# A change to a kernel

A Trainium2 kernel in raw Bass. Each change is traced through the code before it is run; then its result is given, and at the end why.

## The inputs

From the reference program:

~~~python
D_MODEL = 1024
BATCH = 1
SEQ = 256
DEPTH = 1
MEM_LEN = 256
HEAD_DIM = 128
ATTN_HEADS = 6
ATTN_KV_HEADS = 2
ATTN_GROUP = ATTN_HEADS // ATTN_KV_HEADS
WINDOW = 128
BLOCK = 128
ROPE_DIM = HEAD_DIM // 4
ROPE_THETA = 500000.0
LRU_WIDTH = 768
LRU_BLOCKS = 6
LRU_BLOCK_W = LRU_WIDTH // LRU_BLOCKS
CONV_WIDTH = 4
CONV_LEFT = CONV_WIDTH // 2
LRU_C = 8.0
MEM_HEADS = 4
N_BRANCH = 3
PEER_HEADS = 8
PEER_KEYS = 128
PEER_EXPERTS = PEER_KEYS * PEER_KEYS
PEER_QDIM = 256
PEER_HALF = PEER_QDIM // 2
PEER_TOPK = 16
PEER_CHUNK = 128
EPS = 1e-6
NEG_INF = -1e30
ATTN_Q_W = ATTN_HEADS * HEAD_DIM
ATTN_KV_W = ATTN_KV_HEADS * HEAD_DIM
MEM_Q_W = MEM_HEADS * HEAD_DIM
GATE_W = N_BRANCH * D_MODEL
IN_W = ATTN_Q_W + 2 * ATTN_KV_W + 2 * LRU_WIDTH + MEM_Q_W + GATE_W
DEPTH_2 = 2
MIX_WIDTH = 512
N_BRANCH_2 = 4
RET_HEADS = 4
RET_DK = MIX_WIDTH // RET_HEADS
RET_DV = MIX_WIDTH // RET_HEADS
RET_CHUNK = 128
ROPE_BASE = 10000.0
CONV_CH = MIX_WIDTH
CONV_WIDTH_2 = 31
SWA_HEADS = 8
def setup_inputs(seed=0):
    out = dict(first_inputs(seed))
    for name, value in second_inputs(seed + 1).items():
        if name != "x":
            out[name + "_2"] = value
    return out
def setup_inputs(seed=0):
    import zlib
    import numpy as np
    out = dict(_drawn_inputs(seed))
    spreads = {}
    factors = {'attn_sink': 8.0, 'lru_br': 2.734, 'swa_sinks_2': 2.986, 'g_mem': 2.724, 'lru_bi': 2.96}
    for name, (base, spread) in spreads.items():
        noise = np.random.default_rng([zlib.crc32(name.encode()), seed]).standard_normal(out[name].shape)
        drawn = base * np.exp(spread * noise) if base else spread * noise
        out[name] = __import__('jax').numpy.asarray(drawn.astype(out[name].dtype))
    for name, factor in factors.items():
        out[name] = (out[name] * factor).astype(out[name].dtype)
    return out
~~~

## The kernel

This version passes the check below. Parts that the changes do not touch are left out, as marked.

~~~python
import numpy as np
import concourse.bass as bass
from concourse import mybir
ALU = mybir.AluOpType
ACT = mybir.ActivationFunctionType
AXIS_X = mybir.AxisListType.X
F32 = mybir.dt.float32
F32R = mybir.dt.float32r
U32 = mybir.dt.uint32
I32 = mybir.dt.int32
P = 128
TOKENS, D = 256, 1024
TILES = TOKENS // P
KD = D // P
# ... lines 15 to 21 left out
ROPE_DIM, ROPE_THETA = 32, 500000.0
WINDOW = 128
PEER_HEADS, KEYS, TOPK = 8, 128, 16
# ... lines 25 to 34 left out
BRANCH_ORDER = (0, 1, 3, 2)
# ... lines 36 to 74 left out
def shape_constants():
# ... lines 76 to 80 left out
    half = ROPE_DIM // 2
# ... lines 82 to 117 left out
LAYER_CONSTS = ("ret_cos", "ret_sin", "swap2", "decay", "tril", "half_ones")
BIAS_CONSTS = ("bucket", "outside")
def pack(c, names):
    return np.concatenate([c[n] for n in names], axis=1)
# ... lines 122 to 131 stand in the diff
    def __init__(self, hi, lo):
        self.hi, self.lo = hi, lo
    def at(self, f):
        return Pair(f(self.hi), f(self.lo))
class Rounds:
    def __init__(self, k):
        self.k, self.unit, self.stages = k, 0, set()
    def reached(self, key, i):
        return self.unit > self.k.place_of[key, i]
    def run(self, main, sides):
        sides = list(sides)
        for _ in main:
            for s in list(sides):
                if next(s, "end") == "end":
                    sides.remove(s)
        for s in sides:
            for _ in s:
                pass
# ... lines 150 to 152 left out
def pipeline(generators, distance=2):
    waiting, live, rounds = list(generators), [], 0
    while waiting or live:
        if waiting and rounds % distance == 0:
# ... lines 157 to 164 left out
        self.e, self.sem, self.count = engine, k.sem(name), 0
    def then(self, instruction):
        self.count += 1
        instruction.then_inc(self.sem, 1)
        self.e.wait_ge(self.sem, self.count)
class Kernel:
    def __init__(self, nc, dram, out):
        self.nc, self.dram, self.out = nc, dram, out
        self.sems, self.names, self.address = {}, 0, {}
        self.top = (nc.sbuf_base + 63) // 64 * 64
        self.end = nc.sbuf_usable_end
        self.bank = [nc.alloc_psum_tensor(f"stream_bank{i}", [P, 512], F32) for i in range(STREAM_BANKS)]
        self.bank += [nc.alloc_psum_tensor(f"side_bank{i}", [P, 512], F32) for i in range(5)]
        self.free = [self.sem(f"bank_free{i}") for i in range(8)]
        self.uses, self.over, self.bank_of = [0] * 8, {}, {}
# ... lines 180 to 182 left out
        self.tiles()
    def sem(self, name):
        if name not in self.sems:
            self.sems[name] = self.nc.alloc_semaphore(name)
# ... lines 187 to 199 stand in the diff
    def width(self, n):
        return self.plan[n][1].shape[-1]
    def place(self, name, shape, dtype=F32, at=None):
        size = 4 * int(np.prod(shape[1:]))
        size = (size + 31) // 32 * 32
        if at is None:
            at = self.top
            self.top += size
        assert at + size <= self.end, (name, at + size - self.end)
        self.names += 1
        t = self.nc.alloc_sbuf_tensor_at(f"{name}_{self.names}", list(shape), dtype, offset=at)
        self.address[t.name] = at
        return t
    def addr(self, t):
        return self.address[t.name]
    def pair(self, name, shape, at=None):
# ... lines 216 to 232 left out
        self.cols = self.place("cols", [P, COLS_N])
        self.base = base = self.place("base_consts", [P, 2 * P + 1])
        self.ident, self.iota, self.inv_freq = base[:, 0:P], base[:, P:2 * P], base[:, 2 * P:2 * P + 1]
# ... lines 236 to 238 left out
        self.X = self.place("X", [P, TILES, D])
# ... lines 240 to 247 left out
    def mixer_tiles(self, phase):
        self.top = phase
# ... lines 250 to 261 left out
        self.gates = self.place("gates", [P, 24, TOKENS])
        at = self.addr(self.gates)
# ... lines 264 to 272 left out
        self.S = [self.place(f"S{i}", [P, 512]) for i in range(2)]
# ... lines 274 to 277 left out
        self.ang, self.kk = (self.place(n, [P, TOKENS], at=self.addr(self.lru_i) + 1024 * i)
                             for i, n in enumerate(("ang", "kk")))
        self.rope_tmp = self.place("rope_tmp", [P, TOKENS])
        self.x_res = self.place("x_res", [P, TILES, D], at=self.addr(self.qk))
    def peer_tiles(self, phase):
# ... lines 283 to 318 stand in the diff
        widths = {"ret_cos": TOKENS, "ret_sin": TOKENS, "swap2": P, "decay": RET_HEADS * TOKENS, "tril": P, "half_ones": P}
        at, c = 0, {}
        for n in LAYER_CONSTS:
            c[n] = self.lc[:, at:at + widths[n]]
# ... lines 323 to 326 left out
        self.bias = self.place("bias", [P, SWA_HEADS, 2 * P])
# ... lines 328 to 355 left out
        at = self.addr(self.gates2)
# ... lines 357 to 361 left out
STATS = {n: i + 1 for i, n in enumerate(("nm", "nx", "nf", "nl", "n1.0", "n2.0", "n1.1", "n2.1"))}
# ... lines 363 to 366 left out
class Head:
    def __init__(self, k, kind, h, layer=0):
        self.kind, self.h = kind, h
        if kind == "swa":
            self.place = place = h
            c, half = divmod(h, 2)
# ... lines 373 to 414 left out
def pe_program(k):
    nc, pe = k.nc, k.nc.tensor
    mm, U, at = nc.tensor.matmul, k.place_of, Rounds(k)
    unit_mm, tm_mm = k.sem("unit_mm"), k.sem("tm_mm")
    rotation, turn, tm_count = [0, 1, 2], [0], [0]
    k.mm_done = {}
    def take(b, label):
        if k.uses[b]:
            pe.wait_ge(k.free[b], k.uses[b])
        k.uses[b] += 1
        k.over[label] = (k.free[b], k.uses[b])
        k.bank_of[label] = b
        return k.bank[b]
    def mm3(out, l, r, start, stop):
        mm(out, l.hi, r.hi, start=start, stop=False)
        mm(out, l.hi, r.lo, start=False, stop=False)
        return mm(out, l.lo, r.hi, start=False, stop=stop)
# ... lines 432 to 435 left out
    def fm_unit(key, i, rhs, chunks, outs=1, ready=None):
        n = U[key, i]
        w = unit(n)
        bank = take(rotation[turn[0] % len(rotation)], (key, i))
        turn[0] += 1
        for j in range(outs):
            for c in range(chunks):
                if ready is not None:
                    pe.wait_ge(*ready(c))
                a = (j * chunks + c) * P
                last = mm3(bank[:, j * TOKENS:(j + 1) * TOKENS], w.at(lambda t: t[:, a:a + P]),
                           rhs.at(lambda t: t[:, c, :]), c == 0, c == chunks - 1)
        last.then_inc(unit_mm, 1)
        at.unit = n + 1
    def tm_unit(key, i, lhs, first, chunks, width, banks, start, stop, ready=None):
# ... lines 451 to 469 left out
        at.unit = n + 1
    def keep_warm(name):
        bank = take(SIDE + 4, ("warm", name))
        for _ in range(KEEP_WARM):
# ... lines 474 to 495 left out
        bank = take(SIDE + s.place % 2, ("score", s.number))
        for sem, count in ready:
            pe.wait_ge(sem, count)
        for (t, k0, kn), (a, _) in zip(s.segments, s.where):
# ... lines 500 to 505 left out
        bank = take(SIDE + 2, ("turn", s.number))
        pe.wait_ge(k.sem("normed"), s.number + 1)
        for (t, k0, kn), (a, _) in zip(s.segments, s.where):
# ... lines 509 to 513 left out
        bank = take(SIDE + 3, ("head", s.number))
# ... lines 515 to 524 left out
        for half in range(2):
# ... lines 526 to 528 left out
    def mixer():
# ... lines 530 to 532 left out
        for _ in norm_turns(k.m_in, "nm"):
# ... lines 534 to 573 left out
        def rope():
            for c in ROPE_ORDER:
# ... lines 576 to 581 left out
                mm(bank[:, 0:TOKENS], k.swap1, k.qk[:, c, :], start=True, stop=True).then_inc(k.sem("rope_mm"), 1)
# ... lines 583 to 594 left out
        def main():
# ... lines 596 to 611 left out
            for key, n, first, chunks in SPANS:
# ... lines 613 to 618 left out
                part = k.branch.at(lambda t: t[:, first:first + chunks, :])
# ... lines 620 to 625 left out
    def peer():
        keep_warm("nf")
        for _ in norm_turns(k.X, "nf"):
# ... lines 629 to 674 stand in the diff
            one = ep.at(lambda x: x[:, :].unsqueeze(1))
            tm_unit("peer_v", j, one, 0, 1, 1024, banks, j == 0, j == KEYS - 1)
        keep_warm("nl")
    def layer(l):
        name = lambda s: f"{s}.{l}"
        keep_warm(name("n1"))
        for _ in norm_turns(k.X, name("n1")):
# ... lines 682 to 762 left out
        def retention_head(h):
# ... lines 764 to 770 left out
            scores = k.S2[h % 2]
# ... lines 772 to 867 left out
        for _ in norm_turns(k.X, name("n2")):
# ... lines 869 to 882 left out
def act_program(k):
    nc, act = k.nc, k.nc.scalar
    activation, U, at = nc.scalar.activation, k.place_of, Rounds(k)
    unit_mm, own = k.sem("unit_mm"), Own(k, act, "act_own")
# ... lines 887 to 894 left out
    def advance(key, i):
        n = U[key, i]
        hi(n + AHEAD)
        at.unit = n + 1
        return n
    def evict(key, i, dst, func=ACT.Copy, **kw):
        n = advance(key, i)
        b = k.bank_of[key, i]
        act.wait_ge(unit_mm, n + 1)
        activation(dst, k.bank[b][:, 0:TOKENS], func, **kw).then_inc(k.free[b], 1)
# ... lines 905 to 912 left out
        for (t, h), (sem, count) in ready:
# ... lines 914 to 916 left out
        last.then_inc(k.sem("norm_squares"), 1)
        act.wait_ge(k.sem("norm_sums"), STATS[name])
        activation(r, r, ACT.Sqrt, scale=1.0 / D).then_inc(k.sem("norm_roots"), 1)
# ... lines 920 to 928 left out
    def split_hi(dst, src, sem, scale=1.0):
        activation(dst, src, ACT.Copy, scale=scale).then_inc(k.sem(sem), 1)
# ... lines 931 to 935 left out
        src, scale = (k.bank[b], s.scale) if s.bias is None else (s.S, 1.0)
# ... lines 937 to 960 left out
    def mixer():
# ... lines 962 to 968 left out
        for _ in memory:
# ... lines 970 to 991 left out
        def lru_gates(i):
            j, bank = i % LRU_BATCH, k.bank[SIDE + 4]
            for kind in range(2):
# ... lines 995 to 1001 left out
                for d in range(2):
                    last = activation(dst[:, j, d, :], bank[:, d * TOKENS:(d + 1) * TOKENS], ACT.Tanh, scale=0.5,
                                      bias=hb[:, kind * 12 + d * 6 + i:kind * 12 + d * 6 + i + 1])
# ... lines 1005 to 1040 left out
        def attention():
            while not at.reached("qm", MEM_HEADS - 1) or "rope_tables" not in at.stages:
                yield
            act.wait_ge(unit_mm, U["vm", 3] + 1)
# ... lines 1045 to 1093 left out
    def peer():
        act.wait_ge(*k.over["w_out", 1, 1])
        norm_stats("nf", k.X, [((t, h), k.over["w_out", h, t]) for h in range(2) for t in range(TILES)], k.squares2)
        for _ in norm_hi("nf", "g_ffn", k.h2T):
# ... lines 1098 to 1147 stand in the diff
                expert_hi(j + 2)
            advance("peer_v", j)
        norm_stats("nl", k.X, [((t, h), k.over["peer_v", t, h]) for t in range(TILES) for h in range(2)], k.squares2)
    def layer(l):
        name = lambda s: f"{s}.{l}"
        pieces = [(t, h) for t in range(TILES) for h in range(2)]
        if l == 0:
            ready = [(th, (k.sem("x_final"), i + 1)) for i, th in enumerate(pieces)]
# ... lines 1156 to 1158 left out
        for _ in norm_hi(name("n1"), name("norm1"), k.hT2):
# ... lines 1160 to 1165 left out
        def convolution():
# ... lines 1167 to 1185 left out
            for i in range(KM):
                act.wait_ge(k.sem("conv_normed"), KM * l + i + 1)
                own.then(activation(k.cv[:, i, :], k.cv[:, i, :], ACT.Silu, scale=k.col(name("cln_g"), i),
                                    bias=k.col(name("cln_b"), i)))
# ... lines 1190 to 1327 left out
        for _ in norm_hi(name("n2"), name("norm2"), k.hT2):
# ... lines 1329 to 1345 left out
def dve_program(k):
    nc, dve, V = k.nc, k.nc.vector, k.nc.vector
    U, at, own = k.place_of, Rounds(k), Own(k, dve, "dve_own")
    unit_mm, unit_hi, unit_lo = k.sem("unit_mm"), k.sem("unit_hi"), k.sem("unit_lo_dve")
# ... lines 1350 to 1357 left out
    def advance(key, i):
        n = U[key, i]
        lo(n + AHEAD)
        at.unit = n + 1
        return n
    def norm_sums(name):
        sq, r = k.small(name + "_sq", 2 * TILES), k.small(name + "_r", TILES)
        dve.wait_ge(k.sem("norm_squares"), STATS[name])
# ... lines 1366 to 1390 left out
        bank, label, n = k.bank[SIDE + s.place % 2], ("score", s.number), len(s.where)
# ... lines 1392 to 1423 left out
        for half in range(2):
# ... lines 1425 to 1448 left out
    def mixer():
# ... lines 1450 to 1456 left out
        for _ in memory:
# ... lines 1458 to 1538 left out
        def lru():
            yield from tables()
            for i in range(LRU_BLOCKS):
# ... lines 1542 to 1546 left out
                sums = k.bank[SIDE + 4][:, i % 2 * TOKENS:(i % 2 + 1) * TOKENS]
# ... lines 1548 to 1565 left out
            def add(i):
                c = ROPE_ORDER[i]
                dve.wait_ge(k.sem("rope_mul"), i + 1)
                V.tensor_tensor(k.qk[:, c, :], k.qk[:, c, :], turned(i), ALU.add).then_inc(k.free[SIDE + 2 + i % 2], 1)
# ... lines 1570 to 1590 left out
        def main():
# ... lines 1592 to 1606 left out
            for place, (key, n, first, chunks) in enumerate(SPANS):
                while key not in at.stages:
                    yield
                if place == 0:
                    dve.wait_ge(*k.over["gate", 23])
                outs = 2 if chunks == 4 else 1
                for i in range(KD // outs):
                    advance(key, i)
                    gate = k.gates[:, n * KD + i * outs:n * KD + (i + 1) * outs, :]
# ... lines 1616 to 1619 left out
                    else:
                        dve.wait_ge(unit_mm, U[key, i] + 1)
                        own.then(V.scalar_tensor_tensor(product, gate[:, 0, :], 1.0, product, ALU.add, ALU.mult))
                        V.tensor_tensor(total, total, product, ALU.add).then_inc(k.free[b], 1)
# ... lines 1624 to 1630 left out
    def top16(src, values, places):
        own.then(V.max(values[:, 0:8], src))
        own.then(V.max_index(places[:, 0:8], values[:, 0:8], src))
        own.then(V.match_replace(src, values[:, 0:8], src, -3.0e38))
        own.then(V.max(values[:, 8:16], src))
        own.then(V.max_index(places[:, 8:16], values[:, 8:16], src))
    def peer():
        norm_diag("nf")
        for _ in norm_lo("nf", "g_ffn", k.h2T):
# ... lines 1640 to 1727 stand in the diff
        for t in range(TILES):
            for h in range(2):
                cols = slice(h * 512, (h + 1) * 512)
                V.scalar_tensor_tensor(k.X[:, t, cols], k.X[:, t, cols], r[:, t:t + 1], k.g_final[:, cols], ALU.mult,
                                       ALU.mult).then_inc(k.sem("x_final"), 1)
    def layer(l):
        name = lambda s: f"{s}.{l}"
        norm_diag(name("n1"))
        for _ in norm_lo(name("n1"), name("norm1"), k.hT2):
# ... lines 1737 to 1757 left out
        def convolution():
            bank, mean, var = k.bank[SIDE + 4], k.t2[:, 0, :], k.t2[:, 1, :]
            for i in range(KM):
# ... lines 1761 to 1763 left out
                sums = bank[:, i % 2 * TOKENS:(i % 2 + 1) * TOKENS]
# ... lines 1765 to 1770 left out
                V.scalar_tensor_tensor(k.cv[:, i, :], k.cu[:, i, j:j + TOKENS], w(j), sums, ALU.mult, ALU.add).then_inc(
# ... lines 1772 to 1784 left out
            V.tensor_scalar(var, bank[:, TOKENS:2 * TOKENS], 1.0 / MIX, EPS, ALU.mult, ALU.add).then_inc(k.free[SIDE + 4], 1)
# ... lines 1786 to 1791 left out
            for i in range(KM):
# ... lines 1793 to 1795 left out
                V.tensor_tensor(k.ys.lo[:, 4 + i, :], u, k.ys.hi[:, 4 + i, :], ALU.subtract).then_inc(k.sem("conv_lo"), 1)
# ... lines 1797 to 1828 left out
            def add(c):
                dve.wait_ge(k.sem("rot_mul"), 8 * l + c + 1)
                V.tensor_tensor(k.rqk[:, c, :], k.rqk[:, c, :], turned(c), ALU.add).then_inc(k.free[SIDE + 2 + (c + 1) % 2], 1)
# ... lines 1832 to 1918 left out
        def main():
# ... lines 1920 to 1940 left out
            for place, n in enumerate(BRANCH_ORDER):
# ... lines 1942 to 1945 left out
                for i in range(KD // 2):
# ... lines 1947 to 1951 left out
                    first = BRANCH_ORDER[0] * KD + 2 * i
# ... lines 1953 to 1978 left out
        for _ in norm_lo(name("n2"), name("norm2"), k.hT2):
            pass
        for i in range(KF):
# ... lines 1982 to 1988 left out
            dve.wait_ge(unit_mm, n + 1)
            V.tensor_tensor(u, u, k.bank[k.bank_of[up]][:, 0:TOKENS], ALU.mult).then_inc(k.free[k.bank_of[up]], 1)
# ... lines 1991 to 1998 left out
def pool_program(k):
    nc, pool, G = k.nc, k.nc.gpsimd, k.nc.gpsimd
    U, at, own = k.place_of, Rounds(k), Own(k, pool, "pool_own")
    def lo(n):
# ... lines 2003 to 2006 left out
        G.tensor_tensor(k.unit_lo[s][:, 0:w], k.raw[n % RAW_SLOTS][:, 0:w], k.unit_hi[s][:, 0:w],
                        ALU.subtract).then_inc(k.sem("unit_lo_pool"), 1)
    def advance(key, i):
        n = U[key, i]
        lo(n + AHEAD)
        at.unit = n + 1
# ... lines 2013 to 2017 left out
    def mixer():
# ... lines 2019 to 2024 left out
        def rope():
# ... lines 2026 to 2029 left out
            for i, c in enumerate(ROPE_ORDER):
# ... lines 2031 to 2035 left out
                G.tensor_tensor(k.qk[:, c, :], k.qk[:, c, :], k.rope_c[:, :], ALU.mult).then_inc(k.sem("rope_mul"), 1)
                yield
        def tables():
# ... lines 2039 to 2053 left out
            G.tensor_scalar(c8, c8, -LRU_C / 2, None, ALU.mult).then_inc(k.sem("rates"), 1)
        at.run(units(("km", 4), ("vm", 4), ("va", 2), *MIXER_FM, ("gate", 24), ("p_mem", KD // 2), ("p_attn", KD),
                     ("p_lru", KD)), [tables(), rope()])
        for _ in units(("w_out", 8)):
            pass
# ... lines 2059 to 2074 stand in the diff
        name = lambda s: f"{s}.{l}"
        if l == 0:
            pool.wait_ge(k.sem("landed_layer_consts"), 16)
        pool.wait_ge(k.sem("landed_ws"), 16 * (l + 1))
        for i in range(4):
            cols = slice(i * P, (i + 1) * P)
            last = G.tensor_tensor(k.ws[:, cols], k.ws[:, cols], k.tril, ALU.mult)
        last.then_inc(k.sem("ws_masked"), 1)
        def gating_norm():
            while not at.reached(name("gv"), 3):
                yield
            for t in range(TILES):
# ... lines 2087 to 2092 left out
                G.tensor_tensor(v, v, k.lnb[:, MIX:], ALU.add).then_inc(k.sem("gvn"), 1)
# ... lines 2094 to 2098 left out
        def retention():
            for c in range(8):
# ... lines 2101 to 2103 left out
                G.tensor_tensor(k.rqk[:, c, :], k.rqk[:, c, :], k.ret_cos, ALU.mult).then_inc(k.sem("rot_mul"), 1)
# ... lines 2105 to 2111 left out
        for _ in units((name("w_out"), 8)):
# ... lines 2113 to 2116 left out
        for _ in units((name("ffn_out"), KF)):
# ... lines 2118 to 2122 left out
def sp_program(k):
    nc, sp, a, U = k.nc, k.nc.sync, k.dram, k.place_of
    dma = nc.sync.dma_start
    def load(n):
        if n >= RAW_SLOTS:
            sp.wait_ge(*k.lo_ready[n - RAW_SLOTS])
        dma(k.raw[n % RAW_SLOTS][:, 0:k.width(n)], k.plan[n][1]).then_inc(k.sem(f"landed_raw{n % RAW_SLOTS}"), 16)
    loaded = [0]
    def load_until(n):
        while loaded[0] < n:
            load(loaded[0])
            loaded[0] += 1
    def fetch(dst, src, landed):
        dma(dst, src).then_inc(k.sem(landed), 16)
# ... lines 2137 to 2149 left out
    load_until(U["p_attn", 0] + 6)
    sp.wait_ge(k.sem("pv"), HEADS_MIXER)
    fetch(k.x_res[:, :, :], a["x"], "landed_x_res")
    load_until(U["peer_q", 0] + 6)
# ... lines 2154 to 2161 stand in the diff
    fetch(k.lc[:, :], a["layer_consts"], "landed_layer_consts")
    layer_weights(0)
    fetch(k.bias_consts[:, :], a["bias_consts"], "landed_bias_consts")
    fetch(k.rel_bias[0:BUCKETS, :], a["rel_bias"], "landed_bias_consts")
    load_until(U["cg.0", 0] + 19)
    scratch = nc.dram_tensor("bias_scratch", [SWA_HEADS * P * SKEW], F32, kind="Internal").ap()
    sp.wait_ge(*k.over["bias", SWA_HEADS - 2])
    sp.wait_ge(*k.over["bias", SWA_HEADS - 1])
    fetch(scratch.rearrange("(h p m) -> p h m", h=SWA_HEADS, p=P), k.bias_rows[:, :, :], "landed_bias_rows")
    for h in range(SWA_HEADS):
        load_until(U["cg.0", 0] + 19 + h)
        if h == 0:
            sp.wait_ge(k.sem("landed_bias_rows"), 16)
# ... lines 2175 to 2177 left out
    for l in range(1, LAYERS):
        load_until(U[f"cg.{l}", 0] + 6)
        for t in range(TILES):
            for h in range(2):
                sp.wait_ge(*k.over[f"ffn_out.{l - 1}", t, h])
        layer_weights(l)
    load_until(len(k.plan))
    last = f"ffn_out.{LAYERS - 1}"
    for t in range(TILES):
        for h in range(2):
            cols = slice(h * 512, (h + 1) * 512)
            sp.wait_ge(*k.over[last, t, h])
            dma(k.out[:, t, cols], k.X[:, t, cols]).then_inc(k.sem("written"), 16)
    sp.wait_ge(k.sem("written"), 16 * 2 * TILES)
# ... lines 2192 to 2196 left out
    def add(key, array):
        src = a[array]
        for i in range(src.shape[0]):
            plan.append(((key, i), src[i]))
# ... lines 2201 to 2309 left out
~~~

## The check

Each version is built for the chip and then run in the instruction-level simulator with its race detector on. The run must end, and the outputs must be finite and agree with the reference within bounds. A version can fail by a data race, a semaphore race, a deadlock, NaN or inf, wrong values, a read of memory that it has not written, or a refusal by the build. The simulator fills memory that was never written with NaN and refuses most reads of bytes that still belong to an earlier tile. The race detector takes semaphore waits and drains, with what follows from them, as order. Queue order serves between TensorE's matmuls and transposes, except in the row-tile case below; on another engine it does not order a compute instruction's write after an earlier compute instruction's read, whatever the distance. It also counts as data races, when nothing orders them, two engines on one PSUM bank and 32-partition quadrant, reads included; two matmuls from different row tiles of one tiling mode into one bank and quadrant; and two Pool instructions in which different Q7 cores both read or both write the same 16 partitions, the cores being counted from each operand's start partition. A wait on an engine's compute instruction covers its earlier compute instructions. Most reads of SBUF or PSUM bytes last written under another tensor's name are refused, padding included.

## Change 1, to the kernel above

~~~diff
--- before.py
+++ after.py
@@ -122,10 +122,21 @@
 STREAM_BANKS, SIDE = 3, 3
 RAW_SLOTS, SPLIT_SLOTS = 3, 4
 AHEAD = SPLIT_SLOTS - 1
-HOTS, GROUP = 3, 4
+SETS, GROUP = 3, 4
+GROUPS = TOKENS // GROUP
+GATES_FROM, GATES_OVER = 55, 70
+SLOTS_EXP, SLOTS_TURN = (21, 46), (28, 54)
 HEADS_MIXER = MEM_HEADS + Q_HEADS
 TOKEN_MAJOR = ("vm", "va", "w_out", "peer_v", "rv", "gv", "sv", "ffn_out")
-LATE = 70 * 1024
+TOPK_AT = 72 * 1024
+def built_in(g):
+    return GATES_FROM + g * GATES_OVER // GROUPS
+def groups_built(r):
+    return [g for g in range(GROUPS) if built_in(g) == r]
+def tokens_gated(r):
+    return GROUP * sum(built_in(g) + 2 <= r for g in range(GROUPS))
+def units_gated(r):
+    return sum(tokens_gated(j) > 0 for j in range(r + 1))
 def wide(ap, n):
     return ap.unsqueeze(2).to_broadcast([ap.shape[0], ap.shape[1], n])
 class Pair:
@@ -187,13 +198,15 @@
         return self.sems[name]
     def lo_count(self):
         U = self.place_of
-        alone = [(U["peer_u", LATE // 1024] + AHEAD, U["cg.0", 0] + AHEAD)]
+        alone = [(U["peer_v", 0] + AHEAD, U["cg.0", 0] + AHEAD)]
         alone += [(U[f"gt.{l}", 0] - 8 + AHEAD, U[f"ffn_out.{l}", KF - 1] + 1 + AHEAD) for l in range(LAYERS)]
         self.lo_engine, self.lo_ready = [], []
         counts = {"dve": 0, "pool": 0}
         for n in range(len(self.plan)):
             turns = 2 if U["p_attn", 0] + AHEAD <= n < U["peer_q", 0] + AHEAD else 8
             by = "dve" if n % turns == 0 or any(a <= n < b for a, b in alone) else "pool"
+            if U["peer_u", 0] + AHEAD <= n < U["peer_v", 0] + AHEAD:
+                by = "pool"
             counts[by] += 1
             self.lo_engine.append(by)
             self.lo_ready.append((self.sem(f"unit_lo_{by}"), counts[by]))
@@ -283,36 +296,39 @@
         self.top = phase
         self.experts = self.place("experts", [P, KEYS, TOKENS])
         self.h2T = self.pair("h2T", [P, KD, TOKENS])
-        self.slot_T = self.place("slot_T", [P, 3, TOKENS])
+        self.slot_T = self.place("slot_T", [P, 4, TOKENS])
+        x, tail = self.addr(self.X), self.top
+        first, second = (x, x + 3072, tail), (x + 1024, x + 4096, x + 6144)
+        self.distance = [self.place(f"distance{i}", [P, 2, P], at=first[i]) for i in range(SETS)]
+        self.first_hot = [self.place(f"first_hot{i}", [P, 2, P], F32R, at=first[i]) for i in range(SETS)]
+        self.second_hot = [self.place(f"second_hot{i}", [P, 2, 2, P], F32R, at=second[i]) for i in range(SETS)]
         hot = self.addr(self.h2T.hi)
-        self.first_hot = [self.place(f"first_hot{i}", [P, GROUP, P], at=hot + 2048 * i) for i in range(HOTS)]
-        self.second_hot = [self.place(f"second_hot{i}", [P, GROUP, P], at=hot + 2048 * (HOTS + i)) for i in range(HOTS)]
-        self.minus_key = self.place("minus_key", [P, TOKENS], at=hot + 4096 * HOTS)
         self.epair = [self.pair(f"expert_pair{i}", [P, TOKENS], at=hot + i * 2048) for i in range(3)]
         self.g_final = self.place("g_final", [P, D], at=hot + 8192)
         ex = self.addr(self.experts)
         self.squares2 = self.place("squares2", [P, TILES, D], at=ex)
-        at = [ex + LATE]
-        def in_late(name, shape, dtype=F32):
+        at = [ex + TOPK_AT]
+        def in_experts(name, shape, dtype=F32):
             t = self.place(name, shape, dtype, at=at[0])
             at[0] += 4 * int(np.prod(shape[1:]))
             assert at[0] <= ex + 128 * 1024
             return t
         HP = 2 * PEER_HEADS
-        self.queries = in_late("queries", [P, HP, TOKENS])
-        self.sub_keys = in_late("sub_keys", [P, HP, KEYS])
-        self.scores = in_late("key_scores", [P, HP, KEYS])
-        self.top_v = in_late("top_v", [P, HP, TOPK])
-        self.top_i = in_late("top_i", [P, HP, TOPK], U32)
-        self.top_f = in_late("top_f", [P, HP, TOPK])
-        self.pairs = in_late("pair_sums", [P, PEER_HEADS, TOPK, TOPK])
-        self.hot = in_late("hot", [P, PEER_HEADS, TOPK, TOPK])
-        self.best_v = in_late("best_v", [P, PEER_HEADS, TOPK])
-        self.best_p = in_late("best_p", [P, PEER_HEADS, TOPK], U32)
-        self.part_u = in_late("part_u", [P, PEER_HEADS, TOPK], U32)
-        self.part_f = in_late("part_f", [P, PEER_HEADS, TOPK])
-        self.picked = in_late("picked", [P, 3, PEER_HEADS, TOPK])
-        self.gate_sums = in_late("gate_sums", [P, PEER_HEADS])
+        self.queries = in_experts("queries", [P, HP, TOKENS])
+        self.sub_keys = in_experts("sub_keys", [P, HP, KEYS])
+        self.scores = [in_experts(f"key_scores{t}", [P, HP, KEYS]) for t in range(TILES)]
+        self.top_v = in_experts("top_v", [P, HP, TOPK])
+        self.top_i = in_experts("top_i", [P, HP, TOPK], U32)
+        self.top_f = in_experts("top_f", [P, HP, TOPK])
+        self.pairs = in_experts("pair_sums", [P, PEER_HEADS, TOPK, TOPK])
+        self.hot = self.place("hot", [P, PEER_HEADS, TOPK, TOPK], at=self.addr(self.pairs))
+        self.best_v = in_experts("best_v", [P, PEER_HEADS, TOPK])
+        self.best_p = in_experts("best_p", [P, PEER_HEADS, TOPK], U32)
+        self.part_u = in_experts("part_u", [P, PEER_HEADS, TOPK], U32)
+        self.part_f = in_experts("part_f", [P, PEER_HEADS, TOPK])
+        self.picked = in_experts("picked", [P, 3, PEER_HEADS, TOPK])
+        self.gate_sums = in_experts("gate_sums", [P, PEER_HEADS])
+        self.gate_hi = in_experts("gate_hi", [P, TOKENS], F32R)
     def layer_tiles(self, phase):
         self.top = phase
         self.lc = self.place("layer_consts", [P, self.dram["layer_consts"].shape[-1]])
@@ -629,46 +645,46 @@
             pass
         for i in range(2 * PEER_HEADS):
             fm_unit("peer_q", i, k.h2T, KD, ready=chunks_of("nf") if i == 0 else None)
-        def topk():
-            for t in range(TILES):
-                for b4 in range(4):
-                    bank = take(SIDE + b4, ("scores", t, b4))
-                    if t == 0 and b4 == 0:
-                        pe.wait_ge(*k.over["peer_q", 2 * PEER_HEADS - 1])
-                        pe.wait_ge(k.sem("landed_sub_keys"), 16)
-                    for j in range(4):
-                        i = 4 * b4 + j
-                        last = mm(bank[:, j * P:(j + 1) * P], k.queries[:, i, t * P:(t + 1) * P], k.sub_keys[:, i, :],
-                                  start=True, stop=True)
-                    last.then_inc(k.sem("scores_mm"), 1)
-                yield
-                for _ in range(2 * PEER_HEADS + PEER_HEADS + 6 + 4):
-                    yield
-                bank = take(SIDE + 4, ("slots", t))
-                pe.wait_ge(k.sem("slots_picked"), t + 1)
-                for j in range(3):
-                    last = nc.tensor.transpose(bank[:, j * P:(j + 1) * P],
-                                               k.picked[:, j, :, :].rearrange("p a b -> p (a b)"), k.ident)
-                last.then_inc(k.sem("slots_turned"), 1)
-                yield
-            at.stages.add("topk")
-        def activations():
-            for j in range(KEYS):
-                while j == LATE // 1024 and "topk" not in at.stages:
-                    yield
-                fm_unit("peer_u", j, k.h2T, KD)
-                yield
-        at.run(activations(), [topk()])
-        for n in range(TOKENS // GROUP):
-            fh, sh = k.first_hot[n % HOTS], k.second_hot[n % HOTS]
-            bank = take(SIDE + n % 4, ("hot", n))
-            pe.wait_ge(k.sem("hot_dve"), n + 1)
-            pe.wait_ge(k.sem("hot_pool"), n + 1)
-            pe.wait_ge(k.sem("hot_act"), n + 1)
-            for j in range(GROUP):
-                last = mm(bank[:, j * P:(j + 1) * P], fh[:, j, :], sh[:, j, :], start=True, stop=True)
-            last.then_inc(k.sem("hot_mm"), 1)
+        def scores(t):
+            for b4 in range(4):
+                bank = take(SIDE + b4, ("scores", t, b4))
+                for j in range(4):
+                    i = 4 * b4 + j
+                    last = mm(bank[:, j * P:(j + 1) * P], k.queries[:, i, t * P:(t + 1) * P], k.sub_keys[:, i, :],
+                              start=True, stop=True)
+                last.then_inc(k.sem("scores_mm"), 1)
+        def turn_slots(t):
+            bank = take(SIDE + 4, ("slots", t))
+            pe.wait_ge(k.sem("slots_picked"), t + 1)
+            for j in range(3):
+                last = nc.tensor.transpose(bank[:, j * P:(j + 1) * P],
+                                           k.picked[:, j, :, :].rearrange("p a b -> p (a b)"), k.ident)
+            last.then_inc(k.sem("slots_turned"), 1)
+        def spread_gates(g):
+            bank = take(SIDE + g % 2, ("gates", g))
+            for half in range(2):
+                n = 2 * g + half
+                first, second = k.first_hot[n % SETS], k.second_hot[n % SETS]
+                pe.wait_ge(k.sem("first_hot"), n + 1)
+                pe.wait_ge(k.sem("second_hot"), n + 1)
+                for j in range(2):
+                    out = bank[:, (2 * half + j) * P:(2 * half + j + 1) * P]
+                    mm(out, first[:, j, :], second[:, j, 0, :], start=True, stop=False)
+                    last = mm(out, first[:, j, :], second[:, j, 1, :], start=False, stop=True)
+                last.then_inc(k.sem("gates_mm"), 1)
+        pe.wait_ge(*k.over["peer_q", 2 * PEER_HEADS - 1])
+        pe.wait_ge(k.sem("landed_sub_keys"), 16)
+        scores(0)
+        for r in range(KEYS):
+            fm_unit("peer_u", r, k.h2T, KD)
+            if r == 1:
+                scores(1)
+            if r in SLOTS_TURN:
+                turn_slots(SLOTS_TURN.index(r))
+            for g in groups_built(r - 1):
+                spread_gates(g)
         banks = [[take(SIDE + 2 * t + h, ("peer_v", t, h)) for h in range(2)] for t in range(TILES)]
+        pe.wait_ge(k.sem("unit_gated"), units_gated(KEYS - 1))
         for j in range(KEYS):
             ep = k.epair[j % 3]
             pe.wait_ge(k.sem("expert_lo"), j + 1)
@@ -1098,50 +1114,71 @@
             pass
         for i in range(2 * PEER_HEADS):
             evict("peer_q", i, k.queries[:, i, :])
-        def topk():
-            for t in range(TILES):
-                for b4 in range(4):
-                    act.wait_ge(k.sem("scores_mm"), 4 * t + b4 + 1)
-                    activation(k.scores[:, 4 * b4:4 * b4 + 4, :],
-                               k.bank[SIDE + b4][:, :].rearrange("p (a k) -> p a k", a=4), ACT.Copy).then_inc(k.free[SIDE + b4], 1)
-                yield
-                for _ in range(2 * PEER_HEADS + PEER_HEADS + 6 + 1):
-                    yield
-                gate = k.picked[:, 2, :, :]
-                act.wait_ge(k.sem("gate_diff"), t + 1)
-                activation(gate, gate, ACT.Exp).then_inc(k.sem("gate_exp"), 1)
-                yield
-                yield
-                yield
-                act.wait_ge(k.sem("slots_turned"), t + 1)
-                activation(k.slot_T[:, :, t * P:(t + 1) * P],
-                           k.bank[SIDE + 4][:, 0:3 * P].rearrange("p (a k) -> p a k", a=3), ACT.Copy).then_inc(k.free[SIDE + 4], 1)
-                yield
-            at.stages.add("topk")
-        def activations():
-            for j in range(KEYS):
-                while j == LATE // 1024 and "topk" not in at.stages:
-                    yield
-                evict("peer_u", j, k.experts[:, j, :], ACT.Gelu_apprx_tanh)
-                yield
-        at.run(activations(), [topk()])
-        act.wait_ge(*k.over["slots", 1])
-        own.then(activation(k.minus_key[:, :], k.slot_T[:, 1, :], ACT.Copy, scale=-1.0))
-        for n in range(TOKENS // GROUP):
-            sh = k.second_hot[n % HOTS]
-            if n >= HOTS:
-                act.wait_ge(k.sem("hot_mm"), n - HOTS + 1)
-            for j in range(GROUP - 1):
-                t = n * GROUP + j
-                last = activation(sh[:, j, :], k.iota, ACT.Abs, bias=k.minus_key[:, t:t + 1])
+        def score_rows(t):
+            for b4 in range(4):
+                act.wait_ge(k.sem("scores_mm"), 4 * t + b4 + 1)
+                activation(k.scores[t][:, 4 * b4:4 * b4 + 4, :],
+                           k.bank[SIDE + b4][:, :].rearrange("p (a k) -> p a k", a=4), ACT.Copy).then_inc(k.free[SIDE + b4], 1)
+        def gate_exp(t):
+            gate = k.picked[:, 2, :, :]
+            act.wait_ge(k.sem("gate_diff"), t + 1)
+            activation(gate, gate, ACT.Exp).then_inc(k.sem("gate_exp"), 1)
+        def slot_columns(t):
+            cols = slice(t * P, (t + 1) * P)
+            act.wait_ge(k.sem("slots_turned"), t + 1)
+            own.then(activation(k.slot_T[:, 0:3, cols], k.bank[SIDE + 4][:, 0:3 * P].rearrange("p (a k) -> p a k", a=3),
+                                ACT.Copy))
+            activation(k.gate_hi[:, cols], k.slot_T[:, 2, cols], ACT.Copy).then_inc(k.free[SIDE + 4], 1)
+        def first_keys(g, half):
+            n, tokens = 2 * g + half, 2 - half
+            if n == 0:
+                act.wait_ge(k.sem("landed_x_out"), 16 * 2 * TILES)
+            if n >= SETS:
+                act.wait_ge(k.sem("gates_mm"), n - SETS + 1)
+            away, hot = k.distance[n % SETS], k.first_hot[n % SETS]
+            for j in range(tokens):
+                t = g * GROUP + 2 * half + j
+                last = activation(away[:, j, :], k.iota, ACT.Abs, scale=-1.0, bias=k.slot_T[:, 0, t:t + 1])
             own.then(last)
-            activation(sh[:, 0:GROUP - 1, :], sh[:, 0:GROUP - 1, :], ACT.Relu, scale=-1.0, bias=1.0).then_inc(k.sem("hot_act"), 1)
+            activation(hot[:, 0:tokens, :], away[:, 0:tokens, :], ACT.Relu, scale=-1.0, bias=1.0).then_inc(
+                k.sem("first_hot"), 1)
+        def evict_gated(r):
+            b, m = k.bank_of["peer_u", r], tokens_gated(r)
+            act.wait_ge(unit_mm, U["peer_u", r] + 1)
+            if m:
+                if units_gated(r) > 2:
+                    act.wait_ge(k.sem("unit_gated"), units_gated(r) - 2)
+                last = activation(k.bank[SIDE + 2 + r % 2][:, 0:m], k.bank[b][:, 0:m],
+                                  ACT.Gelu_apprx_tanh)
+            if m < TOKENS:
+                last = activation(k.experts[:, r, m:], k.bank[b][:, m:TOKENS], ACT.Gelu_apprx_tanh)
+            last.then_inc(k.free[b], 1)
         def expert_hi(j):
+            if j == 0:
+                act.wait_ge(unit_mm, U["peer_u", KEYS - 1] + 1)
+                act.wait_ge(*k.over["gates", GROUPS - 1])
+            if j == 1:
+                act.wait_ge(k.sem("unit_gated"), units_gated(KEYS - 1))
             if j >= 3:
                 act.wait_ge(unit_mm, U["peer_v", j - 3] + 1)
             split_hi(k.epair[j % 3].hi[:, :], k.experts[:, j, :], "expert_hi")
-        act.wait_ge(*k.over["hot", TOKENS // GROUP - 1])
-        expert_hi(0)
+        score_rows(0)
+        for r in range(KEYS):
+            advance("peer_u", r)
+            groups = groups_built(r)
+            for g in groups:
+                first_keys(g, 0)
+            if r == KEYS - 1:
+                expert_hi(0)
+            evict_gated(r)
+            for g in groups:
+                first_keys(g, 1)
+            if r == 1:
+                score_rows(1)
+            if r in SLOTS_EXP:
+                gate_exp(SLOTS_EXP.index(r))
+            if r in SLOTS_TURN:
+                slot_columns(SLOTS_TURN.index(r))
         expert_hi(1)
         for j in range(KEYS):
             if j + 2 < KEYS:
@@ -1640,88 +1677,102 @@
             pass
         for i in range(2 * PEER_HEADS):
             advance("peer_q", i)
-        def topk():
+        def topk(t):
             pair_shape, hot_shape, best_shape = list(k.pairs.shape), list(k.hot.shape), list(k.best_v.shape)
-            for t in range(TILES):
-                yield
-                for i in range(2 * PEER_HEADS):
-                    if i % 4 == 0:
-                        dve.wait_ge(*k.over["scores", t, i // 4])
-                    top16(k.scores[:, i, :], k.top_v[:, i, :], k.top_i[:, i, :])
-                    yield
-                own.then(V.tensor_copy(k.top_f[:, :, :], k.top_i[:, :, :]))
-                v4 = k.top_v[:, :, :].rearrange("p (h two) k -> p h two k", two=2)
-                own.then(V.tensor_tensor(k.pairs[:, :, :, :], v4[:, :, 0, :].unsqueeze(3).to_broadcast(pair_shape),
-                                         v4[:, :, 1, :].unsqueeze(2).to_broadcast(pair_shape), ALU.add))
-                for h in range(PEER_HEADS):
-                    top16(k.pairs[:, h, :, :].rearrange("p a b -> p (a b)"), k.best_v[:, h, :], k.best_p[:, h, :])
-                    yield
-                f4 = k.top_f[:, :, :].rearrange("p (h two) k -> p h two k", two=2)
-                part_u, part_f, best_p, hot = k.part_u[:, :, :], k.part_f[:, :, :], k.best_p[:, :, :], k.hot[:, :, :, :]
-                for part in range(2):
-                    if part == 0:
-                        own.then(V.tensor_single_scalar(part_u, best_p, 4, ALU.logical_shift_right))
-                    else:
-                        own.then(V.tensor_single_scalar(part_u, best_p, 15, ALU.bitwise_and))
-                    own.then(V.tensor_copy(part_f, part_u))
-                    own.then(V.tensor_tensor(hot, part_f.unsqueeze(3).to_broadcast(hot_shape),
-                                             k.iota[:, 0:TOPK].unsqueeze(1).unsqueeze(1).to_broadcast(hot_shape),
-                                             ALU.is_equal))
-                    yield
-                    own.then(V.tensor_tensor(hot, hot, f4[:, :, part, :].unsqueeze(2).to_broadcast(hot_shape), ALU.mult))
-                    yield
-                    own.then(V.tensor_reduce(k.picked[:, part, :, :], hot, AXIS_X, ALU.add))
-                    yield
-                gate, sums = k.picked[:, 2, :, :], k.gate_sums[:, :]
-                V.tensor_tensor(gate, k.best_v[:, :, :], k.best_v[:, :, 0:1].to_broadcast(best_shape),
-                                ALU.subtract).then_inc(k.sem("gate_diff"), 1)
-                yield
-                yield
-                dve.wait_ge(k.sem("gate_exp"), t + 1)
-                own.then(V.tensor_reduce(sums, gate, AXIS_X, ALU.add))
-                own.then(V.reciprocal(sums, sums))
-                V.tensor_tensor(gate, gate, sums.unsqueeze(2).to_broadcast(best_shape), ALU.mult).then_inc(
-                    k.sem("slots_picked"), 1)
-                yield
-                yield
-                dve.wait_ge(*k.over["slots", t])
-                yield
-            at.stages.add("topk")
-        def activations():
-            for j in range(KEYS):
-                while j == LATE // 1024 and "topk" not in at.stages:
-                    yield
-                advance("peer_u", j)
-                yield
-        at.run(activations(), [topk()])
-        def apply_gates(n):
-            view = k.experts[:, :, n * GROUP:(n + 1) * GROUP]
-            dve.wait_ge(k.sem("hot_mm"), n + 1)
-            V.tensor_tensor(view, view, k.bank[SIDE + n % 4][:, :].rearrange("p (t j) -> p j t", t=GROUP),
-                            ALU.mult).then_inc(k.free[SIDE + n % 4], 1)
-        dve.wait_ge(*k.over["peer_u", KEYS - 1])
-        for n in range(TOKENS // GROUP):
-            fh = k.first_hot[n % HOTS]
-            if n >= HOTS:
-                dve.wait_ge(k.sem("hot_mm"), n - HOTS + 1)
-            for j in range(GROUP - 1):
-                t = n * GROUP + j
-                last = V.tensor_scalar(fh[:, j, :], k.iota, k.slot_T[:, 0, t:t + 1], k.slot_T[:, 2, t:t + 1],
-                                       ALU.is_equal, ALU.mult)
-            last.then_inc(k.sem("hot_dve"), 1)
-            if n:
-                apply_gates(n - 1)
-        apply_gates(TOKENS // GROUP - 1)
+            for i in range(2 * PEER_HEADS):
+                if i % 4 == 0:
+                    dve.wait_ge(*k.over["scores", t, i // 4])
+                top16(k.scores[t][:, i, :], k.top_v[:, i, :], k.top_i[:, i, :])
+            own.then(V.tensor_copy(k.top_f[:, :, :], k.top_i[:, :, :]))
+            v4 = k.top_v[:, :, :].rearrange("p (h two) k -> p h two k", two=2)
+            own.then(V.tensor_tensor(k.pairs[:, :, :, :], v4[:, :, 0, :].unsqueeze(3).to_broadcast(pair_shape),
+                                     v4[:, :, 1, :].unsqueeze(2).to_broadcast(pair_shape), ALU.add))
+            for h in range(PEER_HEADS):
+                top16(k.pairs[:, h, :, :].rearrange("p a b -> p (a b)"), k.best_v[:, h, :], k.best_p[:, h, :])
+            if t:
+                dve.wait_ge(*k.over["slots", t - 1])
+            gate, sums = k.picked[:, 2, :, :], k.gate_sums[:, :]
+            V.tensor_tensor(gate, k.best_v[:, :, :], k.best_v[:, :, 0:1].to_broadcast(best_shape),
+                            ALU.subtract).then_inc(k.sem("gate_diff"), 1)
+            f4 = k.top_f[:, :, :].rearrange("p (h two) k -> p h two k", two=2)
+            part_u, part_f, best_p, hot = k.part_u[:, :, :], k.part_f[:, :, :], k.best_p[:, :, :], k.hot[:, :, :, :]
+            for part in range(2):
+                if part == 0:
+                    own.then(V.tensor_single_scalar(part_u, best_p, 4, ALU.logical_shift_right))
+                else:
+                    own.then(V.tensor_single_scalar(part_u, best_p, 15, ALU.bitwise_and))
+                own.then(V.tensor_copy(part_f, part_u))
+                own.then(V.tensor_tensor(hot, part_f.unsqueeze(3).to_broadcast(hot_shape),
+                                         k.iota[:, 0:TOPK].unsqueeze(1).unsqueeze(1).to_broadcast(hot_shape),
+                                         ALU.is_equal))
+                own.then(V.tensor_tensor(hot, hot, f4[:, :, part, :].unsqueeze(2).to_broadcast(hot_shape), ALU.mult))
+                own.then(V.tensor_reduce(k.picked[:, part, :, :], hot, AXIS_X, ALU.add))
+            dve.wait_ge(k.sem("gate_exp"), t + 1)
+            own.then(V.tensor_reduce(sums, gate, AXIS_X, ALU.add))
+            own.then(V.reciprocal(sums, sums))
+            V.tensor_tensor(gate, gate, sums.unsqueeze(2).to_broadcast(best_shape), ALU.mult).then_inc(
+                k.sem("slots_picked"), 1)
+        iota = k.bank[SIDE + 4][:, 3 * P:4 * P]
+        def second_keys(g, half):
+            n = 2 * g + half
+            if n == 0:
+                dve.wait_ge(k.sem("landed_x_out"), 16 * 2 * TILES)
+            if n >= SETS:
+                dve.wait_ge(k.sem("gates_mm"), n - SETS + 1)
+            if half:
+                t = g * GROUP + GROUP - 1
+                V.tensor_scalar(k.first_hot[n % SETS][:, 1, :], iota, k.slot_T[:, 0, t:t + 1], None, ALU.is_equal)
+            for j in range(2):
+                t = g * GROUP + 2 * half + j
+                last = V.scalar_tensor_tensor(k.second_hot[n % SETS][:, j, :, :],
+                                              iota.unsqueeze(1).to_broadcast([P, 2, P]), k.slot_T[:, 1, t:t + 1],
+                                              k.slot_T[:, 2:4, t:t + 1].to_broadcast([P, 2, P]), ALU.is_equal, ALU.mult)
+            last.then_inc(k.sem("second_hot"), 1)
+        def apply_gates(g, r):
+            tokens = slice(g * GROUP, (g + 1) * GROUP)
+            gates = k.bank[SIDE + g % 2][:, :].rearrange("p (t j) -> p j t", t=GROUP)
+            dve.wait_ge(k.sem("gates_mm"), 2 * g + 2)
+            V.tensor_copy(k.experts[:, r:, tokens], gates[:, r:, :])
+            dve.wait_ge(*k.over["peer_u", r - 1])
+            V.tensor_tensor(k.experts[:, 0:r, tokens], k.experts[:, 0:r, tokens], gates[:, 0:r, :], ALU.mult).then_inc(
+                k.free[SIDE + g % 2], 1)
+        def gate_unit(r):
+            m = tokens_gated(r)
+            if m == 0:
+                return
+            row = k.experts[:, r, 0:m]
+            dve.wait_ge(*k.over["peer_u", r])
+            dve.wait_ge(*k.over["gates", m // GROUP - 1])
+            V.tensor_tensor(row, row, k.bank[SIDE + 2 + r % 2][:, 0:m], ALU.mult).then_inc(
+                k.sem("unit_gated"), 1)
         def expert_lo(j):
             dve.wait_ge(k.sem("expert_hi"), j + 1)
             ep = k.epair[j % 3]
             V.tensor_tensor(ep.lo[:, :], k.experts[:, j, :], ep.hi[:, :], ALU.subtract).then_inc(k.sem("expert_lo"), 1)
+        V.tensor_copy(iota, k.iota)
+        for t in range(TILES):
+            topk(t)
+        for t in range(TILES):
+            cols = slice(t * P, (t + 1) * P)
+            dve.wait_ge(*k.over["slots", t])
+            own.then(V.tensor_tensor(k.slot_T[:, 3, cols], k.slot_T[:, 2, cols], k.gate_hi[:, cols], ALU.subtract))
+        for r in range(KEYS):
+            advance("peer_u", r)
+            if r:
+                gate_unit(r - 1)
+            for g in groups_built(r - 2):
+                apply_gates(g, r)
+            for g in groups_built(r):
+                second_keys(g, 0)
+                second_keys(g, 1)
         expert_lo(0)
+        gate_unit(KEYS - 1)
         expert_lo(1)
         for j in range(KEYS):
             if j + 2 < KEYS:
                 expert_lo(j + 2)
             advance("peer_v", j)
+        dve.wait_ge(k.sem("landed_x_back"), 16 * 2 * TILES)
         add_wide("peer_v", KEYS - 1)
         r = norm_sums("nl")
         dve.wait_ge(k.sem("landed_g_final"), 16)
@@ -2059,16 +2110,6 @@
     def peer():
         for _ in units(("peer_q", 2 * PEER_HEADS), ("peer_u", KEYS)):
             pass
-        pool.wait_ge(*k.over["slots", TILES - 1])
-        pool.wait_ge(k.sem("unit_mm"), U["peer_u", KEYS - 1] + 1)
-        for n in range(TOKENS // GROUP):
-            fh, sh, t = k.first_hot[n % HOTS], k.second_hot[n % HOTS], n * GROUP + GROUP - 1
-            if n >= HOTS:
-                pool.wait_ge(k.sem("hot_mm"), n - HOTS + 1)
-            G.tensor_scalar(fh[:, GROUP - 1, :], k.iota, k.slot_T[:, 0, t:t + 1], k.slot_T[:, 2, t:t + 1], ALU.is_equal,
-                            ALU.mult)
-            G.tensor_scalar(sh[:, GROUP - 1, :], k.iota, k.slot_T[:, 1, t:t + 1], None, ALU.is_equal).then_inc(
-                k.sem("hot_pool"), 1)
         for _ in units(("peer_v", KEYS)):
             pass
     def layer(l):
@@ -2154,8 +2195,20 @@
     sp.wait_ge(k.sem("norm_turned"), TURNS["nf"] + KD // 2)
     sp.wait_ge(k.sem("norm_hi"), TURNS["nf"] + KD // 2)
     fetch(k.sub_keys[:, :, :], a["sub_keys"].rearrange("p (a k) -> p a k", a=2 * PEER_HEADS), "landed_sub_keys")
-    load_until(U["peer_v", 0] + 6)
-    sp.wait_ge(*k.over["hot", TOKENS // GROUP - 1])
+    x_scratch = nc.dram_tensor("x_scratch", [P, TILES, D], F32, kind="Internal").ap()
+    pieces = [(t, slice(h * 512, (h + 1) * 512)) for t in range(TILES) for h in range(2)]
+    sp.wait_ge(k.sem("norm_squares"), STATS["nf"])
+    for i, (t, cols) in enumerate(pieces):
+        load_until(U["peer_u", 0] + 8 + i)
+        fetch(x_scratch[:, t, cols], k.X[:, t, cols], "landed_x_out")
+    load_until(U["peer_v", 0] + 4)
+    sp.wait_ge(k.sem("gates_mm"), 2 * GROUPS)
+    sp.wait_ge(k.sem("landed_x_out"), 16 * 2 * TILES)
+    for i, (t, cols) in enumerate(pieces):
+        load_until(U["peer_v", 0] + 4 + i)
+        fetch(k.X[:, t, cols], x_scratch[:, t, cols], "landed_x_back")
+    load_until(U["peer_v", 0] + 10)
+    sp.wait_ge(k.sem("unit_mm"), U["peer_u", KEYS - 1] + 1)
     fetch(k.g_final[:, :], a["g_final"], "landed_g_final")
     load_until(U["cg.0", 0] + 6)
     sp.wait_ge(k.sem("x_final"), 4)
~~~

### Trace

1. The diff, in order.
- Constants and helpers: SETS, GROUPS = 64, `built_in`, `tokens_gated`, `units_gated`, TOPK_AT = 72 KiB.
- `lo_count`: all lo splits of the peer_u span go to Pool.
- `peer_tiles`: slot_T gets four rows. distance, first_hot and second_hot sit in X plus a tail, two score tiles exist, hot aliases pairs, and gate_hi is new.
- PE: `scores`, `turn_slots`, `spread_gates` in banks SIDE and SIDE+1, then a wait on unit_gated.
- ACT: key distances, `evict_gated` into banks SIDE+2 and SIDE+3, gate_hi, `expert_hi`.
- DVE: topk made linear, iota in bank SIDE+4, `second_keys`, `apply_gates`, `gate_unit`, wait on landed_x_back.
- Pool: hot block removed.
- SP: X saved to x_scratch and brought back.

2. Schedule numbers. `built_in(0)=55`, `built_in(1)=56`, `built_in(63)=55+4410//64=123`. The slope 70/64 exceeds 1, so a unit has at most one group. Spreads run at r=56..124 and applies at r=57..125, all below 128. `tokens_gated(57)=4` and `tokens_gated(125)=256`; `units_gated(r)=r-56`, finally 71.

3. Scratch bytes. From 72K: queries to 88K, sub_keys to 96K, scores to 104K and 112K, top_v/i/f to 115K, pairs to 123K, four 512-byte tiles to 125K, picked to 126.5K, gate_sums 32 bytes, gate_hi to 127.5K+32. The assertion at 128K holds. Growth past the experts is 1 KiB of slot_T and a 1 KiB tail; the total depends on omitted sizes.

4. X overlay. X is 8192 bytes. first_hot 0 takes 0..1023, second_hot 0 1024..3071, first_hot 1 3072..4095, and second_hot 1 and 2 4096..8191. first_hot 2 is at the tail, where nothing later in the phase is placed. distance shares first_hot's address: does a read meet the wrong name? ACT writes away, `own.then(last)` waits, and Relu reads away and writes hot. With half 1, ACT touches token 0 only and DVE writes `first_hot[...][:, 1, :]`. PE reads only bytes last written as first_hot.

5. Set reuse. n waits for gates_mm ≥ n-2, which is the completion of n-3. At n=3, gates_mm 1 covers n=0. DVE's uncounted first_hot write precedes the `second_hot` increment, so PE's wait covers it. Both engines wait for landed_x_out ≥ 64 before n=0, so the save's reads are over.

6. Save and return of X. SP waits for norm_squares at STATS["nf"], behind ACT's waits on the w_out additions. Return waits for gates_mm ≥ 128 and landed_x_out ≥ 64; DVE waits for landed_x_back ≥ 64 before `add_wide`. The Trainium skill's DMA page says a partial count does not tell which bytes landed; both waits take the full four-transfer count.

7. Topk before r=55. PE's scores(1) takes banks freed by `score_rows(0)`, and separate score tiles avoid a write over DVE's reads. ACT at r=21 waits for gate_diff 1. PE and ACT at r=28 turn slots 0, which DVE topk(1) awaits before rewriting picked. Neither needs topk(1). Its best_v rewrite follows the topk(0) gate_exp wait, issued after gate_diff. pairs are read to the end by awaited top16 steps before hot overwrites them.

8. iota in bank SIDE+4. DVE writes columns 384..511 after norm_lo("nf"), which depends on PE work after keep_warm("nf"). Can the transposes collide with this copy? PE waits for slots_picked, a later DVE increment. DVE's next access comes after `k.over["slots", 1]`, so ACT's slot reads are over. The transposes write 0..383; per the Trainium skill's PSUM page, starting a group clears bits, not data, so iota stays.

9. Operands. `second_keys` has one PSUM tensor and one SBUF tensor, with scalar slot_T[1]. Rows 2:4 broadcast to [P,2,P]. Row 2 rounds to F32R and row 3 holds gate minus gate_hi, so two matmuls restore gate precision. Both matmul operands are F32R. The gate reader's subtraction is awaited before any hot build on DVE.

10. Expert bytes, g=0. At DVE r=57 the copy fills rows 57..127, tokens 0..3. It overwrites topk scratch, but slots 1 and the awaited gate_hi subtraction end every scratch reader; queries' readers are ordered PE to ACT to DVE. Rows 0..56 were written whole by ACT, and `k.over["peer_u", 56]` precedes the multiply. ACT unit 57 starts at m=4, disjoint from the copy. A middle group, g=32, is built at 90 and applied at 92: rows 0..91 are multiplied, and unit 92 has m=132, including tokens 128..131. Last, g=63 multiplies rows 0..124 and copies rows 125..127. No token is gated twice or missed.

11. Gated row reads. Unit 57 puts its gelu into SIDE+3; unit 59 reuses it after unit_gated ≥ 1, which is unit 57. `gate_unit(57)` waits for ACT and for `k.over["gates", 0]`, which covers the preceding copy. At r=125..127 only the PSUM activation remains and carries the bank free. ACT rows from 72 up wait for unit_gated ≥ 14 or more, so DVE's scratch reads are past.

12. Cycle test at a middle r. ACT first_keys(g,1) needs half 0 of spread(g-1), at PE step r at latest. That needs bank evict(r-3), bank free from apply(g-3) at DVE step r-1 at latest, and keys from step r-1. DVE's gate_unit(r-1) needs evict(r-1), which needs unit r-1's matmuls and gate_unit(r-3). Each dependency points backward, with no cycle.

13. End. ACT's expert_hi(0) waits for unit 127's matmuls, so h2T.hi may be overwritten, and for gates 63, applied at DVE r=125. DVE expert_lo(0) needs only that, then gate_unit(127). expert_hi(1) waits for unit_gated 71. PE also waits 71 before writing SIDE+2 and SIDE+3 for peer_v. g_final waits for the final peer_u matmul before using h2T.lo.

14. Splits and loads. Pool owns lo for n from peer_u0+3 to peer_v0+2, and its removed hot block leaves no waiter on hot_pool. DVE resumes at peer_v0+3 through advance("peer_v",0). SP's load of peer_v0+6 needs that, and DVE's landed_x_back wait comes only after all its peer_v advances. No circular wait forms.

15. Weighing. No fault was reached. The riskiest new access is the tensor_copy of gates over expert rows that held topk scratch; `dve.wait_ge(*k.over["slots", t])` with the awaited subtraction closes it. Residual doubt lies in omitted space and helper lines. The forecast is a pass.

Verdict before the run: it passes the check (chance of passing: 83 in 100).

### Result

The version passed the check. It also gave the right result on a Trainium2 chip.

## Why change 1 passed

A near version failed with a data race:

~~~text
PsumBankConflict: PSUM bank conflict (core 0): PE WRITE(side_bank3) and the earlier Activation WRITE(side_bank3) both use PSUM bank 6, partitions 0-31, and nothing orders them: the earlier instruction is Activation instruction #1022 and engine PE is only synchronized with Activation instructions through #1021.
Prior Instruction I-19228 : ACT Activation wait:S[unit_gated]>=69 out=[dt.float32@side_bank3_set:[[512, 128], [1, 256]]] in=[dt.float32@stream_bank2_set:[[512, 128], [1, 256]], 0, 1, 0] func=ActivationFunctionType.Gelu_apprx_tanh  update:S[bank_free2]++1
[cut]
~~~

From that version to this one:

~~~diff
--- before.py
+++ after.py
@@ -685,4 +685,5 @@
                 spread_gates(g)
         banks = [[take(SIDE + 2 * t + h, ("peer_v", t, h)) for h in range(2)] for t in range(TILES)]
+        pe.wait_ge(k.sem("unit_gated"), units_gated(KEYS - 1))
         for j in range(KEYS):
             ep = k.epair[j % 3]
~~~

The tightest place is the handover of banks `SIDE + 2` and `SIDE + 3` from gating to peer_v. The `take` calls there wait only for frees from `score_rows(1)`. The ACT writes in `evict_gated` increment `k.free[b]` of the stream bank, and `gate_unit` increments `unit_gated`; neither frees the side bank.

`expert_lo(0)` does not cover this. ACT issues `expert_hi(0)` before `evict_gated(127)`, and DVE issues `expert_lo(0)` before `gate_unit(KEYS - 1)`. PE could therefore begin peer_v while ACT's last gelu writes, or DVE reads, bank 3+3 = 6.

The near version lacks only `pe.wait_ge(k.sem("unit_gated"), units_gated(KEYS - 1))`. Its message fits: the ACT write waits for `unit_gated` >= 69, which is 71-2 for unit 127, and 127 % 2 selects side_bank3. PE is ordered only through ACT #1021, likely `expert_hi(0)`; #1022 is the gelu.

With the wait, PE needs 71. Increment 71 comes from `gate_unit(127)`, which first waits for `k.over["peer_u", 127]`, so both users are finished. The deciding rule is the check's one on two engines in a bank and quadrant, named in the message; the Trainium skill's PSUM page also calls this a hardware error. The chip result given is a pass; none is given for the near version.

The trace in hindsight. Step 13 decided it: "PE also waits 71 before writing SIDE+2 and SIDE+3 for peer_v". It names the exact line, but does not say that `expert_lo(0)` leaves unit 127 uncovered. Recounts of `units_gated`, group 32, the scratch bytes and the X overlay agree.

Step 15 ranked the `tensor_copy` over topk scratch as riskiest; the near run shows the bank handover was also one line from failing.

Steps 3 and 15 leave the space total and helper lines open, and step 8's ordering after `keep_warm("nf")` and step 6's w_out waits rest partly on left-out lines. The passing build settles space, and the simulator pass supports the rest for this check.

To carry over. When a change lends a PSUM bank to another engine without going through its take and free counter, check that the bank's next taker waits for the last borrowed write and read. A wait on an earlier instruction of the same engine, such as `expert_hi(0)` here, does not cover a later one.
